# A change to a kernel

A Trainium2 kernel in raw Bass. Each change is traced through the code before it is run; then its result is given, and at the end why.

## The inputs

From the reference program:

~~~python
D_MODEL = 1024
BATCH = 1
SEQ = 512
DEPTH = 1
CHUNK = 64
Q_BLOCK = 128
A_HEADS = 8
A_HEAD_DIM = 64
A_WIDTH = A_HEADS * A_HEAD_DIM
B_HEADS = 8
B_Q_RANK = 256
B_KV_RANK = 128
B_NOPE = 64
B_ROPE = 32
B_V_DIM = 64
B_WIDTH = B_HEADS * B_V_DIM
ROPE_BASE = 10000.0
FFN_HIDDEN = 2816
NORM_EPS = 1e-6
NEG_INF = -1e30
IN_SIZES = (A_WIDTH, A_WIDTH, A_WIDTH, A_HEADS, B_Q_RANK, B_KV_RANK, B_ROPE, D_MODEL, D_MODEL)
IN_WIDTH = 3 * A_WIDTH + A_HEADS + B_Q_RANK + B_KV_RANK + B_ROPE + 2 * D_MODEL
NSA_HEADS = 16
NSA_KV_GROUPS = 2
NSA_HEADS_PER_GROUP = NSA_HEADS // NSA_KV_GROUPS
NSA_HEAD_DIM = 64
CMP_BLOCK = 32
CMP_STRIDE = 16
CMP_HIDDEN = 256
SLC_BLOCK = 64
SLC_TOPN = 16
WINDOW = 512
ROPE_THETA = 500000.0
ROPE_DIM = NSA_HEAD_DIM // 4
FORCED_SCORE = 1.0e4
RET_HEADS = 8
RET_KEY_DIM = 64
RET_VAL_DIM = 128
RET_CHUNK = 128
RET_ROPE_THETA = 10000.0
D_FF = 2816
EPS = 1e-6
GN_EPS = 1e-5
NEG_INF_2 = -1e30
NSA_Q_W = NSA_HEADS * NSA_HEAD_DIM
D_IN = sum(IN_WIDTHS)
def setup_inputs(seed=0):
    out = dict(first_inputs(seed))
    for name, value in second_inputs(seed + 1).items():
        if name != "x":
            out[name + "_2"] = value
    return out
def setup_inputs(seed=0):
    import zlib
    import numpy as np
    out = dict(_drawn_inputs(seed))
    spreads = {}
    factors = {'q_a_norm_g': 8.0,
     'kv_a_norm_g': 6.924,
     'b_gate': 8.0,
     'ffn1_norm_2': 5.867,
     'mix_norm_2': 4.389,
     'cmp_pos_emb_2': 52.201,
     'ret_gn_gain_2': 23.613,
     'ffn2_norm_2': 20.52,
     'final_norm_2': 22.416}
    for name, (base, spread) in spreads.items():
        noise = np.random.default_rng([zlib.crc32(name.encode()), seed]).standard_normal(out[name].shape)
        drawn = base * np.exp(spread * noise) if base else spread * noise
        out[name] = __import__('jax').numpy.asarray(drawn.astype(out[name].dtype))
    for name, factor in factors.items():
        out[name] = (out[name] * factor).astype(out[name].dtype)
    return out
~~~

## The kernel

This version passes the check below. Parts that the changes do not touch are left out, as marked.

~~~python
from contextlib import ExitStack
import numpy as np
import concourse.bass as bass
from concourse import mybir
P = 128
D = 1024
S = 512
KT = D // P
TB = S // P
FF = 2816
FT = FF // P
RING = 4
LOOKAHEAD = 2
CW = KT * P
# ... lines 15 to 17 left out
KOFF = [sum(S - P * j for j in range(b)) for b in range(TB + 1)]
# ... lines 19 to 27 left out
HALF_PI = float(np.float32(np.pi / 2))
SWAP16 = [(n + 16) % 32 for n in range(32)]
SWAP8 = [n + 8 if n < 8 else n - 8 if n < 16 else n for n in range(32)]
STAGES = [
# ... lines 32 to 38 stand in the diff
_n = 0
for _name, _count in STAGES:
    FIRST[_name] = _n
# ... lines 42 to 52 left out
def build_program(nc, stream, xt, cols, tables, rows, decays, pos, w2, out):
    top = ExitStack()
    with top:
        origin = -(-nc.sbuf_base // 32) * 32
        top.enter_context(nc.sbuf_tensor("arena", [P, (nc.sbuf_top - nc.sbuf_base) // 4 - 16], F32))
        def sb(name, shape, dt, at):
            assert origin + at + 4 * int(np.prod(shape[1:])) <= nc.sbuf_usable_end, name
            return nc.alloc_sbuf_tensor_at(name, shape, dt, offset=origin + at)
        def sem(name):
            return top.enter_context(nc.semaphore(name))
        K = 1024
        T2 = 2 * K
        w_raw = sb("w_raw", [P, 2, CW], F32, 0)
        w_hi = sb("w_hi", [P, RING, CW], F32R, 8 * K)
        w_lo = sb("w_lo", [P, RING, CW], F32R, 24 * K)
        x = sb("x", [P, KT, S], F32, 40 * K)
        xn_hi = sb("xn_hi", [P, KT, S], F32R, 56 * K)
        xn_lo = sb("xn_lo", [P, KT, S], F32R, 72 * K)
        ident = sb("ident", [P, P], F32, 88 * K)
# ... lines 72 to 77 left out
        small = sb("small", [P, 128], F32, 98 * K)
        w2_sb = sb("w2_sb", [P, 4, P], F32, 99 * K)
        A0 = 101 * K
# ... lines 81 to 87 left out
        hid = sb("hid", [P, 2, S], F32, A0 + 92 * K)
        banks = [top.enter_context(nc.psum_tensor(f"bank{b}", [P, S], F32)) for b in range(8)]
        loaded = [sem("w_loaded0"), sem("w_loaded1")]
        split_hi = sem("w_split_hi")
        split_lo = sem("w_split_lo")
        used = sem("chunks_used")
        consts_in = sem("consts_in")
        consts_made = sem("consts_made")
        x_in = [sem("x_in0"), sem("x_in1")]
        passed = sem("passed")
        stored = sem("stored")
# ... lines 99 to 101 left out
        def high_part(act, ring, slot):
            act.wait_ge(loaded[slot % 2], 32 * ring + 16 * (slot // 2 + 1))
            act.wait_ge(used, RING * ring + (slot + 1))
            nc.scalar.activation(w_hi[:, slot, :], w_raw[:, slot % 2, :], ACT.Copy).then_inc(split_hi, 1)
        def low_part(dve, ring, slot):
            dve.wait_ge(split_hi, RING * ring + (slot + 1))
            nc.vector.tensor_tensor(w_lo[:, slot, :], w_raw[:, slot % 2, :], w_hi[:, slot, :],
                                    ALU.subtract).then_inc(split_lo, 1)
        def ahead(part, eng, first, j, i=0, n=0):
            if n or first + j + LOOKAHEAD < CHUNKS:
                part(eng, *place(first, j + LOOKAHEAD, i, n))
        def apart(eng):
            eng.sem_inc(passed, 1)
        def finished(eng, first, j, i=0, n=0):
            ring, slot = place(first, j, i, n)
            eng.wait_ge(used, RING * ring + (slot + 1 + RING))
        def ready(pe, first, j, i=0, n=0):
            ring, slot = place(first, j, i, n)
            pe.wait_ge(split_lo, RING * ring + (slot + 1))
            return slot
# ... lines 122 to 125 left out
        def tile_chunk(slot, to, b_hi, b_lo, at=0, tiles=KT, normed=None):
            order = normed[1] if normed else list(range(tiles))
            for n, k in enumerate(order):
                if normed:
                    nc.tensor.wait_ge(normed[0][0], normed[0][1] - len(order) + n + 1)
                last = mm3(to, w_hi[:, slot, (at + k) * P:(at + k + 1) * P], w_lo[:, slot, (at + k) * P:(at + k + 1) * P],
                           b_hi[:, k, :], b_lo[:, k, :], n == 0, n == tiles - 1)
            return last
        norm_sems = {k: sem(f"norm_{k}") for k in ("squared", "summed", "root", "recip", "scaled", "hi", "lo", "low")}
        norms = dict.fromkeys(norm_sems, 0)
        def count_up(**added):
            before = dict(norms)
# ... lines 138 to 140 left out
        def norm(name, src, order, gain, source_done, bank, width, dst=None,
# ... lines 142 to 146 left out
            def act_part(act):
# ... lines 148 to 164 left out
            def pe_part(pe):
# ... lines 166 to 169 left out
            def dve_part(dve):
# ... lines 171 to 179 left out
            def pool_part(pool):
# ... lines 181 to 185 left out
            done = (s["lo"], b["lo"] + count) if dst else (s["scaled"], b["scaled"] + count)
            return act_part, pe_part, dve_part, pool_part, done
        ORDER = [7, 0, 1, 2, 3, 4, 5, 6]
        ffn_sems = {k: sem(f"ffn_{k}") for k in ("scaled", "silu", "product", "hi", "lo", "x")}
        ffns = [0]
        def feed_forward(name, factor, gain, source_done, order):
# ... lines 192 to 198 left out
            def pe_part(pe):
                slot = ready(pe, first_in, 0)
                pe.wait_ge(s["product"], b + 1)
                for n, k in enumerate(order):
# ... lines 203 to 209 left out
                    nc.tensor.matmul(banks[7][:], ones[:], sq[:, n % 2, :], start=n == 0, stop=n == KT - 1,
                                     skip_group_check=True).then_inc(m["summed"], 1)
# ... lines 212 to 238 left out
            def act_part(act):
# ... lines 240 to 265 left out
            def dve_part(dve):
# ... lines 267 to 296 left out
            def pool_part(pool):
                if first_one:
                    pool.sem_inc(s["lo"], 2)
# ... lines 300 to 314 left out
        def skip(eng):
# ... lines 316 to 335 left out
        def turns(eng, count, body):
# ... lines 337 to 339 left out
        def attention(name, start, q_raw, k_raw, v_raw, y, y_tile, scale, latent):
# ... lines 341 to 350 left out
            def pe_part(pe):
# ... lines 352 to 388 left out
                def gates(slot, tiles):
# ... lines 390 to 417 left out
            def act_part(act):
# ... lines 419 to 421 left out
                    act.sem_inc(s["gate"], 1)
# ... lines 423 to 447 left out
                def gate(i, j, n):
# ... lines 449 to 475 left out
            def dve_part(dve):
                begin(dve)
                dve.sem_inc(s["biased"], 4)
                dve.sem_inc(s["lo"], 2)
# ... lines 480 to 522 left out
            def pool_part(pool):
# ... lines 524 to 581 left out
        def copies_out(name, first, count, dst, normed=None):
            s = sem(f"{name}_copied")
            def act_part(act):
                with act.Fori(0, count // 4) as i:
                    for j in range(4):
                        ahead(high_part, act, first, j, i, 4)
            def pe_part(pe):
                with pe.Fori(0, count // 4) as i:
                    for j in range(4):
                        slot = ready(pe, first, j, i, 4)
                        pe.wait_ge(s, 4 * i + (j + 1))
                        tile_chunk(slot, banks[j][:], xn_hi, xn_lo, normed=normed if j == 0 else None
                                   ).then_inc(used, 1)
            def dve_part(dve):
                dve.sem_inc(s, 4)
                with dve.Fori(0, count // 4) as i:
                    for j in range(4):
                        ahead(low_part, dve, first, j, i, 4)
                        finished(dve, first, j, i, 4)
                        nc.vector.tensor_copy(dst[:, 4 * i + j, :], banks[j][:]).then_inc(s, 1)
            return act_part, pe_part, dve_part, skip, (s, count + 4)
        def mixer1(norm_done):
# ... lines 604 to 608 left out
            fv, ff, fc = FIRST["b1_v"], FIRST["b1_fk"], FIRST["b1_c"]
            def pe_part(pe):
# ... lines 611 to 650 left out
            def act_part(act):
# ... lines 652 to 668 left out
            def dve_part(dve):
# ... lines 670 to 691 left out
                nc.vector.tensor_tensor(lft_lo[:], banks[3][:, 0:32], lft_hi[:], ALU.subtract).then_inc(s["lft_lo"], 1)
# ... lines 693 to 700 left out
            def pool_part(pool):
# ... lines 702 to 707 left out
            u = {k: sem(f"b1_up_{k}") for k in ("copied", "v", "rope_dve", "rope_act", "kr_hi", "ready",
                                                "pos")}
            def up_pe(pe):
                pe.wait_ge(*att[4])
                for j in range(4):
                    slot = ready(pe, fu, j)
                    if j < 3:
                        for n in range(4 if j < 2 else 8):
# ... lines 716 to 724 left out
                            last.then_inc(u["ready"] if n < (3 if j < 2 else 7) else used, 1)
                    else:
# ... lines 727 to 730 left out
                        last.then_inc(used, 1)
            def up_act(act):
# ... lines 733 to 740 left out
                nc.scalar.activation(ks_hi[64:P, :], y1[64:P, 7, :], ACT.Copy).then_inc(u["kr_hi"], 1)
                ahead(high_part, act, fu, 3)
                act.wait_ge(u["copied"], 8)
                for g in range(8, 16):
                    if g < 15:
                        act.wait_ge(u["ready"], g - 1)
                    else:
                        finished(act, fu, 2)
                    nc.scalar.activation(mk[:, g - 8, :], banks[g % 4][:], ACT.Copy).then_inc(u["copied"], 1)
            def up_dve(dve):
# ... lines 751 to 769 left out
                for j in range(2):
                    ahead(low_part, dve, fu, j)
                    for n in range(4):
                        g = 4 * j + n
                        if n < 3:
                            dve.wait_ge(u["ready"], g + 1 - j)
# ... lines 776 to 778 left out
                    if j == 0:
# ... lines 780 to 784 left out
                        step(nc.vector.tensor_tensor(y1[r, 7, :], y1[r, 7, :], rope_c[r, :], ALU.mult))
                        step(nc.vector.tensor_tensor(y1[r, 7, :], y1[r, 7, :], rope_t[r, :], ALU.add))
                        step(nc.vector.tensor_copy(rope_c[96:P, :], rope_s[96:P, :]))
                ahead(low_part, dve, fu, 2)
                dve.wait_ge(u["copied"], 8)
                for b in range(2):
                    q = mq[r, 4 * b:4 * b + 4, :]
                    table = rope_c[r, :].rearrange("p (o s) -> p o s", o=1).to_broadcast([64, 4, S])
                    step(nc.vector.tensor_tensor(q, q, table, ALU.mult))
                dve.wait_ge(u["kr_hi"], 1)
                step(nc.vector.tensor_tensor(ks_lo[r, :], y1[r, 7, :], ks_hi[r, :], ALU.subtract))
                ahead(low_part, dve, fu, 3)
                finished(dve, fu, 3)
# ... lines 798 to 800 left out
                pool.wait_ge(*att[4])
                pool.dma_start(rope_i[64:P, :], pos.partition_broadcast(64)).then_inc(u["pos"], 16)
            up = (up_act, up_pe, up_dve, up_pool)
# ... lines 804 to 829 stand in the diff
                            last = tile_chunk(slot, banks[base + bank][:], y_hi, y_lo, at, tiles)
                            if at + tiles == KT:
                                last.then_inc(used, 1)
                with pe.Fori(0, 2) as i:
# ... lines 834 to 842 stand in the diff
                    act.wait_ge(*w)
                for _, _, _, raw, y_hi, _ in branches:
                    for k in range(raw.shape[1]):
                        nc.scalar.activation(y_hi[:, k, :], raw[:, k, :], ACT.Copy).then_inc(s["y_hi"], 1)
                if raw_gates:
                    with act.Fori(0, KT // 4) as i:
                        for t in range(4):
                            for g in range(2):
                                nc.scalar.activation(gate_tile(i, t, g), gate_tile(i, t, g), ACT.Sigmoid,
                                                     bias=col[:, bass.ds(i * 4 + (bias + g * KT + t), 1)]
                                                     ).then_inc(s["gate"], 1)
                with act.Fori(0, KT // turns) as i:
                    for t in range(turns):
# ... lines 856 to 867 stand in the diff
                    for j in range(4):
                        ahead(high_part, act, fo, j, i, 4)
            def dve_part(dve):
                for w in start:
                    dve.wait_ge(*w)
                dve.sem_inc(s["gated"], 4)
                tile = 0
# ... lines 875 to 888 stand in the diff
                                                    banks[4 * (t % 2) + 2 + g][:], ALU.mult).then_inc(s["gated"], 1)
                dve.sem_inc(s["x"], 4)
                with dve.Fori(0, 2) as i:
                    for j in range(4):
                        ahead(low_part, dve, fo, j, i, 4)
                        finished(dve, fo, j, i, 4)
                        nc.vector.tensor_tensor(x[:, 4 * i + j, :], x[:, 4 * i + j, :], banks[j][:],
                                                ALU.add).then_inc(s["x"], 1)
            def pool_part(pool):
# ... lines 898 to 910 stand in the diff
        m1_lo = sb("m1_lo", [P, KT, S], F32R, A0 + 16 * K)
        nsa_c = sb("nsa_c", [P, S], F32, A0)
        nsa_s = sb("nsa_s", [P, S], F32, A0 + 2 * K)
# ... lines 914 to 919 left out
        gates = sb("gates", [P, TB, 48], F32, A0 + 10 * K)
# ... lines 921 to 927 left out
        hidden_k = sb("hidden_k", [P, 2, 64], F32, A0 + 15 * K)
        hidden_v = sb("hidden_v", [P, 2, 2, P], F32, A0 + 16 * K)
        a_raw = sb("a_raw", [P, KT, S], F32, A0 + 16 * K)
        nqk = sb("nqk", [P, 12, S], F32, A0 + 32 * K)
        nv = sb("nv", [P, TB, 256], F32, A0 + 56 * K)
# ... lines 933 to 940 stand in the diff
        nk_hi = sb("nk_hi", [P, 2, S], F32R, A0 + 64 * K)
        nk_lo = sb("nk_lo", [P, 2, S], F32R, A0 + 68 * K)
        nvs_hi = sb("nvs_hi", [P, TB, 2, P], F32R, A0 + 72 * K)
# ... lines 944 to 951 left out
        c_top, c_total, c_inverse, nguard = (small[:, 32 + 8 * n:40 + 8 * n] for n in range(4))
# ... lines 953 to 972 left out
        m2_hi = sb("m2_hi", [P, KT, S], F32R, A0 + 80 * K)
        m2_lo = sb("m2_lo", [P, KT, S], F32R, A0)
        m2_temps = sb("m2_temps", [P, 2, 2, S], F32, A0 + 96 * K)
# ... lines 976 to 982 stand in the diff
                for tile in (nsa_c, nsa_s, ret_c, ret_s, cmp_c, cmp_s, cmp_add, cmp_keep):
                    n = int(np.prod(tile.shape[1:]))
                    to = tile[:].rearrange("p a b -> p (a b)") if len(tile.shape) == 3 else tile[:]
                    pool.dma_start(to, rows[:, at:at + n]).then_inc(t["tables"], 16)
# ... lines 987 to 993 stand in the diff
                return (fm, 2 * n + 1) if n < 8 else (fk, n - 8)
            def pe_part(pe):
                for j in range(2):
                    slot = ready(pe, fv, j)
                    for n in range(4):
                        k, w = 4 * j + n, slice(n * 256, (n + 1) * 256)
                        for tb in range(TB):
                            at = slice(tb * P, (tb + 1) * P)
                            last = mm3(banks[4 + tb][:, 0:256], xn_hi[:, k, at], xn_lo[:, k, at], w_hi[:, slot, w],
# ... lines 1003 to 1035 stand in the diff
                last.then_inc(t["gate_t"], 1)
                pe.wait_ge(t["gelu"], 4)
                for half in range(2):
                    last = nc.tensor.matmul(banks[0][:, 0:64], w2_sb[:, half, :], hidden_k[:, half, :],
                                            start=half == 0, stop=half == 1)
                last.then_inc(t["kv"], 1)
                for g in range(2):
                    for half in range(2):
                        last = nc.tensor.matmul(banks[1][:, g * P:(g + 1) * P], hidden_v[:, half, g, :],
                                                w2_sb[:, 2 + half, :], start=half == 0, stop=half == 1,
# ... lines 1046 to 1084 stand in the diff
                                nc.vector.tensor_tensor(blk[r, kv, 8 * a:8 * a + 8, 32 * g:32 * g + 31],
                                                        view[:, :, a:a + 31], emb, ALU.add).then_inc(t["blk"], 1)
                finished(dve, fv, 1)
                for tb in range(TB):
# ... lines 1089 to 1101 stand in the diff
                dve.wait_ge(t["kv"], 1)
                nc.vector.stream_shuffle(kc_sw[:], banks[0][:, 0:64], SWAP8).then_inc(t["kc"], 1)
                nc.vector.tensor_tensor(kc_raw[:], banks[0][:, 0:64], cmp_c[:], ALU.mult).then_inc(t["kc"], 1)
                dve.wait_ge(t["kc"], 1)
                nc.vector.tensor_tensor(kc_sw[:], kc_sw[:], cmp_s[:], ALU.mult).then_inc(t["kc"], 1)
                dve.wait_ge(t["kc"], 3)
                nc.vector.tensor_tensor(kc_raw[:], kc_raw[:], kc_sw[:], ALU.add).then_inc(t["kc"], 1)
                dve.wait_ge(t["kv"], 3)
                nc.vector.tensor_copy(vc_raw[:], banks[1][:, 0:256].rearrange("p (g d) -> p g d", g=2)
                                      ).then_inc(t["kc"], 1)
            def pool_part(pool):
                pool.wait_ge(*norm_done)
                nc.gpsimd.memset(blk[:], 0.0).then_inc(consts_made, 1)
# ... lines 1115 to 1133 stand in the diff
            s = {k: sem(f"nsa_{k}") for k in ("k_hi", "k_lo", "q_hi", "q_lo", "scored", "biased", "negated", "exp",
                                              "guard", "inverse", "scaled", "turned", "hi", "lo", "summed",
                                              "out", "c_scored", "c_dve", "c_exp", "c_turned", "c_hi", "c_lo", "r_swapped", "zero",
                                              "r_sines", "r_out", "r_done")}
            frqk = FIRST["b2_rqk"]
            units = [(0, 0), (0, 1), (1, 0), (1, 1)]
            def v_twice(g, m):
                return nv[:, :, bass.ds(g * 64 + 128 * m, 64)].rearrange("p t (o d) -> p t o d", o=1).to_broadcast(
# ... lines 1142 to 1150 left out
            def pe_part(pe):
# ... lines 1152 to 1157 left out
                with pe.Fori(0, 2) as g:
# ... lines 1159 to 1167 left out
                    def turn(i, u, kb):
                        pe.wait_ge(s["lo"], 16 * i + (4 * u + kb + 1))
# ... lines 1170 to 1176 left out
                    def values(i, u, kb):
                        j, m = units[u]
                        pe.wait_ge(s["lo"], 16 * i + (4 * u + kb + 3))
# ... lines 1180 to 1204 left out
                    def body(i, more, p):
                        for u in range(4):
# ... lines 1207 to 1217 left out
                            if u == 3:
                                last.then_inc(used, 1)
# ... lines 1220 to 1233 left out
            def act_part(act):
                begin(act)
                act.sem_inc(s["out"], 1)
                with act.Fori(0, 2) as g:
                    act.wait_ge(s["summed"], 72 * g + 9)
                    for m in range(2):
                        nc.scalar.activation(nk_hi[:, m, :], nqk[:, g + (8 + 2 * m), :], ACT.Copy).then_inc(s["k_hi"], 1)
                        nc.scalar.activation(twice(nvs_hi, m), v_twice(g, m),
                                             ACT.Copy).then_inc(s["k_hi"], 1)
                    nc.scalar.activation(vcs_hi[:], vc_raw[:, g, :], ACT.Copy).then_inc(s["k_hi"], 1)
                    nc.scalar.activation(kc_hi[:], kc_raw[:, bass.ds(g * 32, 32)], ACT.Copy).then_inc(s["k_hi"], 1)
# ... lines 1245 to 1296 left out
            def dve_part(dve):
                begin(dve)
                dve.sem_inc(s["biased"], 4)
                dve.sem_inc(s["lo"], 2)
# ... lines 1301 to 1306 left out
                with dve.Fori(0, 2) as g:
# ... lines 1308 to 1349 left out
                    add = cmp_add[:].rearrange("p (o t) n -> p o t n", o=1).to_broadcast([P, 2, TB, 32])
# ... lines 1351 to 1404 left out
            def pool_part(pool):
# ... lines 1406 to 1440 left out
        def retention(before):
# ... lines 1442 to 1478 left out
            def pe_part(pe):
# ... lines 1480 to 1522 left out
            def act_part(act):
# ... lines 1524 to 1526 left out
                act.sem_inc(s["gate"], 1)
# ... lines 1528 to 1569 left out
                    nc.scalar.activation(r_qk[:, tile, :], r_qk[:, tile, :], ACT.Silu).then_inc(s["gate"], 1)
            def dve_part(dve):
                begin(dve)
                dve.sem_inc(s["weighted"], 4)
                dve.sem_inc(s["done"], 1)
# ... lines 1575 to 1603 left out
            def pool_part(pool):
                begin(pool)
                pool.sem_inc(s["lo"], 4)
# ... lines 1607 to 1661 left out
        def _(sp):
            sp.dma_start(col[:], cols[:, P:2 * P]).then_inc(x_in[0], 16)
            for half in range(2):
                tiles = slice(4 * half, 4 * half + 4)
                sp.dma_start(x[:, tiles], xt.rearrange("p (k s) -> p k s", s=S)[:, tiles]).then_inc(x_in[half], 16)
            for slot in range(2):
                sp.dma_start(w_raw[:, slot, :], stream[slot]).then_inc(loaded[slot], 16)
            sp.dma_start(ident[:], cols[:, 0:P]).then_inc(consts_in, 16)
# ... lines 1670 to 1691 left out
        def _(pe):
            pe.sem_inc(used, RING)
# ... lines 1694 to 1700 left out
        def _(dve):
            nc.vector.memset(ones[:], 1.0).then_inc(consts_made, 1)
            for half in range(2):
                dve.wait_ge(x_in[half], (32, 16)[half])
# ... lines 1705 to 1717 left out
def _tiles(w):
    k, n = w.shape
    return w.reshape(k // P, P, n // P, P).transpose(2, 1, 0, 3).reshape(n // P, P, k)
def _token_major(w):
    k, n = w.shape
    per = CW // n
    return w.reshape(k // P // per, per, P, n).transpose(0, 2, 1, 3).reshape(-1, P, CW)
def _pad(w, n=P):
    return np.concatenate([w, np.zeros((w.shape[0], n - w.shape[1]), w.dtype)], 1)
# ... lines 1727 to 1730 left out
def pack_first(a):
# ... lines 1732 to 1740 left out
    gates = np.stack([_tiles(ga), _tiles(gb)], 1).reshape(-1, P, CW)
# ... lines 1742 to 1746 left out
def pack_cols(a):
# ... lines 1748 to 1755 left out
    cols[0:8, COLS["bf"]] = a["b_forget"].reshape(-1)
    half = np.float32(10000.0) ** (-np.arange(16, dtype=np.float32) / 16)
    cols[64:, COLS["freq"]] = np.tile(half, 4)
# ... lines 1759 to 1762 left out
    put("pos", a["cmp_pos_emb_2"][0].reshape(16, P).T)
    return np.concatenate([np.eye(P, dtype=np.float32), cols], 1)
def shape_tables():
# ... lines 1766 to 1769 left out
    return np.concatenate([cumul, tri, chunk], 1).astype(np.float32)
def _twice(w):
    return np.concatenate([w, w], 1)
def pack_second(a):
# ... lines 1774 to 1791 stand in the diff
    row = np.arange(P) % 64
    def rope(positions, freq, sign, rotated):
        angle = positions.astype(np.float32)[None, :] * freq[:, None]
# ... lines 1795 to 1804 left out
    rows = [*rope(tokens, *nsa), *rope(tokens, *ret), *rope(windows, *nsa),
            np.where(seen, 0.0, -1e30).reshape(P, P), seen.reshape(P, P)]
    return np.concatenate([r.astype(np.float32) for r in rows], 1)
# ... lines 1808 to 1833 left out
~~~

## The check

Each version is built for the chip and then run in the instruction-level simulator with its race detector on. The run must end, and the outputs must be finite and agree with the reference within bounds. A version can fail by a data race, a semaphore race, a deadlock, NaN or inf, wrong values, a read of memory that it has not written, or a refusal by the build. The simulator fills memory that was never written with NaN and refuses most reads of bytes that still belong to an earlier tile.

## Change 1, to the kernel above

~~~diff
--- before.py
+++ after.py
@@ -32,7 +32,7 @@
     ("b1_qk", 8), ("b1_c", 3), ("b1_fk", 1), ("b1_v", 4), ("b1_up", 4),
     ("b1_gates", 16), ("b1_merge", 8), ("b1_out", 8), ("f0_in", 2 * FT), ("f0_down", FT),
     ("f1_in", 2 * FT), ("f1_down", FT),
-    ("b2_cmp", 4), ("b2_v", 2), ("b2_g", 1), ("b2_w1_q", 16), ("b2_k", 4), ("b2_rqk", 8), ("b2_rv", 8),
+    ("b2_cmp", 2), ("b2_v", 2), ("b2_g", 1), ("b2_w1_q", 16), ("b2_k", 2), ("b2_rqk", 8), ("b2_rv", 8),
     ("b2_gr", 8), ("b2_merge", 32), ("b2_out", 8), ("f2_in", 2 * FT), ("f2_down", FT),
 ]
 FIRST = {}
@@ -804,26 +804,31 @@
             lat = attention("b1_b", [(u["rope_dve"], 18), (u["copied"], 16), (u["v"], 4)], mq, mk,
                             mv, y1, 4, 96.0 ** -0.5, True)
             return front, att, up, lat
+        merge_sems = {k: sem(f"merge_{k}") for k in ("y_hi", "y_lo", "gate", "gated", "sum", "hi", "lo", "x")}
+        merges = dict.fromkeys(("y", "gate", "gated", "sum", "hi", "lo", "x"), 0)
         def merge(name, start, m_hi, m_lo, temps, branches, per, bias, raw_gates=None):
             def gate_tile(i, t, g):
                 return raw_gates[g][:, i * turns + t, :] if raw_gates else temps[:, t % 2, g, :]
             gate_chunks = 0 if raw_gates else 2
-            s = {k: sem(f"{name}_merge_{k}") for k in ("y_hi", "y_lo", "gate", "gated", "sum", "hi", "lo", "x")}
+            s, c0 = merge_sems, dict(merges)
             fm, fo = FIRST[f"{name}_merge"], FIRST[f"{name}_out"]
             turns = 4 if per == 1 else 2
             N = per * turns
             ny = sum(b[3].shape[1] for b in branches)
+            for k, n in (("y", ny), ("gate", 2 * KT), ("gated", 2 * KT + 4), ("sum", KT), ("hi", KT), ("lo", KT + 2),
+                         ("x", KT + 4)):
+                merges[k] += n
             def pe_part(pe):
                 for w in start:
                     pe.wait_ge(*w)
                 with pe.Fori(0, KT // turns) as i:
                     for t in range(turns):
                         base = 4 * (t % 2)
-                        pe.wait_ge(s["gated"], 2 * turns * i + 2 * (t + 1))
+                        pe.wait_ge(s["gated"], 2 * turns * i + (2 * (t + 1) + c0["gated"]))
                         for g in range(gate_chunks):
                             slot = ready(pe, fm, per * t + g, i, N)
                             tile_chunk(slot, banks[base + g][:], xn_hi, xn_lo).then_inc(used, 1)
-                        pe.wait_ge(s["y_lo"], ny)
+                        pe.wait_ge(s["y_lo"], c0["y"] + ny)
                         for chunk, at, bank, raw, y_hi, y_lo in branches:
                             tiles = raw.shape[1]
                             slot = ready(pe, fm, per * t + chunk, i, N)
@@ -834,9 +839,9 @@
                     for j in range(4):
                         slot = ready(pe, fo, j, i, 4)
                         if j == 0:
-                            pe.wait_ge(s["lo"], KT + 2)
-                            pe.wait_ge(s["gated"], 2 * KT + 4)
-                        pe.wait_ge(s["x"], 4 * i + (j + 1))
+                            pe.wait_ge(s["lo"], c0["lo"] + KT + 2)
+                            pe.wait_ge(s["gated"], c0["gated"] + 2 * KT + 4)
+                        pe.wait_ge(s["x"], 4 * i + (j + 1 + c0["x"]))
                         tile_chunk(slot, banks[j][:], m_hi, m_lo).then_inc(used, 1)
             def act_part(act):
                 for w in start:
@@ -856,12 +861,12 @@
                         for g in range(gate_chunks):
                             ahead(high_part, act, fm, per * t + g, i, N)
                             finished(act, fm, per * t + g, i, N)
-                            act.wait_ge(s["lo"], turns * i + (t + 1))
+                            act.wait_ge(s["lo"], turns * i + (t + 1 + c0["lo"]))
                             nc.scalar.activation(gate_tile(i, t, g), banks[4 * (t % 2) + g][:],
                                                  ACT.Sigmoid).then_inc(s["gate"], 1)
                         for c in range(gate_chunks, per):
                             ahead(high_part, act, fm, per * t + c, i, N)
-                        act.wait_ge(s["sum"], turns * i + (t + 1))
+                        act.wait_ge(s["sum"], turns * i + (t + 1 + c0["sum"]))
                         nc.scalar.activation(m_hi[:, i * turns + t, :], gate_tile(i, t, 0),
                                              ACT.Copy).then_inc(s["hi"], 1)
                 with act.Fori(0, 2) as i:
@@ -875,14 +880,14 @@
                 for _, _, _, raw, y_hi, y_lo in branches:
                     for k in range(raw.shape[1]):
                         tile += 1
-                        dve.wait_ge(s["y_hi"], tile)
+                        dve.wait_ge(s["y_hi"], c0["y"] + tile)
                         nc.vector.tensor_tensor(y_lo[:, k, :], raw[:, k, :], y_hi[:, k, :],
                                                 ALU.subtract).then_inc(s["y_lo"], 1)
                 with dve.Fori(0, KT // turns) as i:
                     for t in range(turns):
                         for c in range(per):
                             ahead(low_part, dve, fm, per * t + c, i, N)
-                        dve.wait_ge(s["gate"], 2 * turns * i + 2 * (t + 1))
+                        dve.wait_ge(s["gate"], 2 * turns * i + (2 * (t + 1) + c0["gate"]))
                         finished(dve, fm, per * t + per - 1, i, N)
                         for g in range(2):
                             nc.vector.tensor_tensor(gate_tile(i, t, g), gate_tile(i, t, g),
@@ -898,13 +903,13 @@
                 pool.sem_inc(s["lo"], 2)
                 with pool.Fori(0, KT // turns) as i:
                     for t in range(turns):
-                        pool.wait_ge(s["gated"], 2 * turns * i + 2 * (t + 1) + 4)
+                        pool.wait_ge(s["gated"], 2 * turns * i + (2 * (t + 1) + 4 + c0["gated"]))
                         nc.gpsimd.tensor_tensor(gate_tile(i, t, 0), gate_tile(i, t, 0), gate_tile(i, t, 1),
                                                 ALU.add).then_inc(s["sum"], 1)
-                        pool.wait_ge(s["hi"], turns * i + (t + 1))
+                        pool.wait_ge(s["hi"], turns * i + (t + 1 + c0["hi"]))
                         nc.gpsimd.tensor_tensor(m_lo[:, i * turns + t, :], gate_tile(i, t, 0),
                                                 m_hi[:, i * turns + t, :], ALU.subtract).then_inc(s["lo"], 1)
-            return act_part, pe_part, dve_part, pool_part, (s["x"], 5)
+            return act_part, pe_part, dve_part, pool_part, (s["x"], c0["x"] + 5)
         y1_hi = sb("y1_hi", [P, KT, S], F32R, W0)
         y1_lo = sb("y1_lo", [P, KT, S], F32R, A0 + 52 * K)
         m1_hi = sb("m1_hi", [P, KT, S], F32R, A0 + 32 * K)
@@ -933,8 +938,9 @@
         swapped = sb("swapped", [P, 2, S], F32, A0 + 92 * K)
         ck = sb("ck", [P, 4, S], F32, A0 + 60 * K)
         blk = sb("blk", [P, 2, 16, 64], F32, A0 + 68 * K)
-        blk_hi = sb("blk_hi", [P, 2, 16, 64], F32R, A0 + 76 * K)
-        blk_lo = sb("blk_lo", [P, 2, 16, 64], F32R, A0 + 84 * K)
+        blk_parts = sb("blk_parts", [P, 2, 16, 2, 64], F32R, A0 + 76 * K)
+        pre = sb("pre", [P, 2, 256], F32, A0 + 98 * K)
+        fold = small[:, 64:128]
         gate_fm = sb("gate_fm", [P, S], F32, A0 + 96 * K)
         nq_hi = sb("nq_hi", [P, 2, S], F32R, A0 + 60 * K)
         nq_lo = sb("nq_lo", [P, 2, S], F32R, A0)
@@ -976,7 +982,8 @@
         def mixer2(n_mix2, x_done):
             norm_done = n_mix2[4]
             t = {k: sem(f"b2_{k}") for k in ("tables", "v", "gate", "gate_t", "gates", "blk", "hi", "lo", "hid",
-                                             "gelu", "kv", "kc", "pad")}
+                                             "gelu", "kv", "kc", "pad", "pre")}
+            k_twice = sem("b2_k_twice")
             def tables_in(pool):
                 pool.wait_ge(*x_done)
                 at = 0
@@ -987,7 +994,28 @@
                     at += n
             parts.append((skip, skip, skip, tables_in))
             parts.append(n_mix2)
-            cmp = copies_out("b2_cmp", FIRST["b2_cmp"], 4, ck, (norm_done, ORDER))
+            fc = FIRST["b2_cmp"]
+            ck_copied = sem("b2_ck_copied")
+            ck_done = (ck_copied, 6)
+            def cmp_pe(pe):
+                for kv in range(2):
+                    slot = ready(pe, fc, kv)
+                    tile_chunk(slot, banks[kv][:], xn_hi, xn_lo, normed=(norm_done, ORDER) if kv == 0 else None
+                               ).then_inc(used, 1)
+            def cmp_act(act):
+                for kv in range(2):
+                    ahead(high_part, act, fc, kv)
+                for kv in range(2):
+                    finished(act, fc, kv)
+                    for half in range(2):
+                        r, other = (slice(64 * h, 64 * h + 64) for h in (half, 1 - half))
+                        nc.scalar.activation(ck[r, 2 * kv + 1, :], banks[kv][other, :], ACT.Copy).then_inc(ck_copied, 1)
+            def cmp_dve(dve):
+                for kv in range(2):
+                    ahead(low_part, dve, fc, kv)
+                    finished(dve, fc, kv)
+                    nc.vector.tensor_copy(ck[:, 2 * kv, :], banks[kv][:]).then_inc(ck_copied, 1)
+            cmp = (cmp_act, cmp_pe, cmp_dve, skip)
             fv, fg, fm, fk = (FIRST[f"b2_{n}"] for n in ("v", "g", "w1_q", "k"))
             q = {k: sem(f"b2_q_{k}") for k in ("swapped", "sines", "out", "done")}
             def place_of(n):
@@ -1003,33 +1031,41 @@
                                        w_lo[:, slot, w], k == 0, k == KT - 1)
                     last.then_inc(used, 1)
                 slot = ready(pe, fg, 0)
-                pe.wait_ge(*cmp[4])
+                pe.wait_ge(*ck_done)
                 tile_chunk(slot, banks[0][:], xn_hi, xn_lo).then_inc(used, 1)
                 pe.wait_ge(t["gate"], 1)
                 pe.wait_ge(t["v"], 4)
+                def folded(kv):
+                    pe.wait_ge(t["hid"], kv + 1)
+                    for half in range(2):
+                        last = nc.tensor.matmul(banks[6 + kv][:, 64 * half:64 * half + 64],
+                                                pre[:, kv, half * P:(half + 1) * P], fold, start=True, stop=True,
+                                                skip_group_check=True)
+                    last.then_inc(t["pre"], 1)
                 for c in range(8):
-                    kv, half, part = c // 4, c % 4 // 2, c % 2
-                    slot_1, slot_q = ready(pe, fm, 2 * c), ready(pe, fm, 2 * c + 1)
-                    if c % 4 == 0:
+                    kv, part = c // 4, c % 4
+                    slot = ready(pe, fm, 2 * c)
+                    if part == 0:
                         pe.wait_ge(t["lo"], kv + 1)
+                    for n in range(4):
+                        k, w = 4 * part + n, slice(n * 256, (n + 1) * 256)
+                        both = blk_parts[:, kv, k].rearrange("p t n -> p (t n)")
+                        nc.tensor.matmul(banks[4 + kv][:, 0:256], both, w_hi[:, slot, w], start=k == 0, stop=False,
+                                         skip_group_check=True)
+                        last = nc.tensor.matmul(banks[4 + kv][:, 0:256], both, w_lo[:, slot, w], start=False,
+                                                stop=k == 15, skip_group_check=True)
+                    last.then_inc(used, 1)
+                    slot = ready(pe, fm, 2 * c + 1)
                     pe.wait_ge(q["out"], c + 1)
-                    for n in range(8):
-                        k, w = 8 * part + n, slice(n * P, (n + 1) * P)
-                        hidden_in = [banks[4 + c // 2][:, 0:64], blk_hi[:, kv, k, :], blk_lo[:, kv, k, :]]
-                        q_in = [banks[c % 4][:], xn_hi[:, n, :], xn_lo[:, n, :]]
-                        for m, (a, b) in enumerate(((w_hi, 1), (w_hi, 2), (w_lo, 1))):
-                            last_1 = nc.tensor.matmul(hidden_in[0], a[:, slot_1, w], hidden_in[b], start=k + m == 0,
-                                                      stop=k == 15 and m == 2, skip_group_check=True)
-                            last_q = nc.tensor.matmul(q_in[0], a[:, slot_q, w], q_in[b], start=n + m == 0,
-                                                      stop=n == 7 and m == 2, skip_group_check=True)
-                            if n == 7 and m == 2:
-                                last_1.then_inc(used, 1)
-                                last_q.then_inc(used, 1)
-                for n in range(8, 12):
+                    tile_chunk(slot, banks[c % 4][:], xn_hi, xn_lo).then_inc(used, 1)
+                    if c == 4:
+                        folded(0)
+                for n in range(8, 10):
                     slot = ready(pe, *place_of(n))
                     pe.wait_ge(q["out"], n + 1)
                     tile_chunk(slot, banks[n % 4][:], xn_hi, xn_lo).then_inc(used, 1)
-                pe.wait_ge(q["out"], 12 + 4)
+                folded(1)
+                pe.wait_ge(q["out"], 10 + 4)
                 for tb in range(TB):
                     last = nc.tensor.transpose(banks[2][:, 48 * tb:48 * tb + 48], gate_fm[0:48, tb * P:(tb + 1) * P],
                                                ident[0:48, 0:48])
@@ -1046,39 +1082,43 @@
                                                 skip_group_check=True)
                     last.then_inc(t["kv"], 1)
             def act_part(act):
+                def gelus(kv):
+                    act.wait_ge(t["pre"], kv + 1)
+                    for half in range(2):
+                        before = banks[6 + kv][:, 64 * half:64 * half + 64]
+                        if kv == 0:
+                            nc.scalar.activation(hidden_k[:, half, :], before, ACT.Gelu_apprx_tanh
+                                                 ).then_inc(t["gelu"], 1)
+                        else:
+                            nc.scalar.activation(
+                                hidden_v[:, half].rearrange("p g (f n) -> p g f n", f=4),
+                                before.rearrange("p (g o n) -> p g o n", g=2, o=1).to_broadcast([P, 2, 4, 32]),
+                                ACT.Gelu_apprx_tanh).then_inc(t["gelu"], 1)
                 for j in range(2):
                     ahead(high_part, act, fv, j)
                     act.wait_ge(t["blk"], 8 * (j + 1))
-                    nc.scalar.activation(blk_hi[:, j], blk[:, j], ACT.Copy).then_inc(t["hi"], 1)
+                    nc.scalar.activation(blk_parts[:, j, :, 0, :], blk[:, j], ACT.Copy).then_inc(t["hi"], 1)
                 ahead(high_part, act, fg, 0)
                 finished(act, fg, 0)
                 nc.scalar.activation(gate_fm[0:48, :], banks[0][0:48, :], ACT.Sigmoid).then_inc(t["gate"], 1)
                 for c in range(8):
                     ahead(high_part, act, fm, 2 * c)
                     ahead(high_part, act, fm, 2 * c + 1)
-                    if c % 2:
-                        finished(act, fm, 2 * c)
-                        half = c % 4 // 2
-                        pre = banks[4 + c // 2][:, 0:64]
-                        if c < 4:
-                            nc.scalar.activation(hidden_k[:, half, :], pre, ACT.Gelu_apprx_tanh).then_inc(t["gelu"], 1)
-                        else:
-                            nc.scalar.activation(
-                                hidden_v[:, half].rearrange("p g (f n) -> p g f n", f=4),
-                                pre.rearrange("p (g o n) -> p g o n", g=2, o=1).to_broadcast([P, 2, 4, 32]),
-                                ACT.Gelu_apprx_tanh).then_inc(t["gelu"], 1)
-                for j in range(4):
+                    if c == 5:
+                        gelus(0)
+                for j in range(2):
                     ahead(high_part, act, fk, j)
+                gelus(1)
             def dve_part(dve):
                 dve.sem_inc(q["out"], 4)
-                dve.wait_ge(*cmp[4])
+                dve.wait_ge(*ck_done)
                 dve.wait_ge(consts_made, 3)
                 for kv in range(2):
                     ahead(low_part, dve, fv, kv)
                     for g in range(2):
                         for half in range(2):
                             r = slice(64 * half, 64 * half + 64)
-                            view = ck[r, 2 * kv + g, :].rearrange("p (n k two) -> p two k n", k=8, two=2)[:, half]
+                            view = ck[r, 2 * kv + (g != half), :].rearrange("p (n k two) -> p two k n", k=8, two=2)[:, half]
                             for a in range(2):
                                 at = COLS["pos"] + 8 * a
                                 emb = col[r, at:at + 8].rearrange("p (k o) -> p k o", o=1).to_broadcast([64, 8, 31])
@@ -1089,13 +1129,23 @@
                     nc.vector.tensor_copy(nv[:, tb, :], banks[4 + tb][:, 0:256]).then_inc(t["v"], 1)
                 ahead(low_part, dve, fg, 0)
                 dve.wait_ge(t["tables"], 128)
-                for n in range(12):
+                nc.vector.tensor_tensor(fold, ident[:, 0:64], ident[:, 64:P], ALU.add)
+                for n in range(10):
                     for c in ((2 * n, 2 * n + 1) if n < 8 else (n - 8,)):
                         ahead(low_part, dve, fm if n < 8 else fk, c)
                     finished(dve, *place_of(n))
+                    if n in (3, 7):
+                        nc.vector.tensor_copy(pre[:, n // 4, :], banks[4 + n // 4][:, 0:256]).then_inc(t["hid"], 1)
                     dve.wait_ge(q["done"], n + 1)
                     nc.vector.stream_shuffle(swapped[:, n % 2, :], banks[n % 4][:], SWAP8).then_inc(q["swapped"], 1)
-                    nc.vector.tensor_tensor(nqk[:, n, :], banks[n % 4][:], nsa_c[:], ALU.mult).then_inc(q["out"], 1)
+                    if n < 8:
+                        nc.vector.tensor_tensor(nqk[:, n, :], banks[n % 4][:], nsa_c[:], ALU.mult).then_inc(q["out"], 1)
+                    else:
+                        for g in range(2):
+                            r = slice(64 * g, 64 * g + 64)
+                            last = nc.vector.tensor_tensor(nqk[r, 2 * n - 8 + g, :], banks[n % 4][r, :], nsa_c[r, :],
+                                                           ALU.mult)
+                        last.then_inc(q["out"], 1)
                 dve.wait_ge(t["gate_t"], 1)
                 nc.vector.tensor_copy(gates[:], banks[2][:, 0:192].rearrange("p (t h) -> p t h", t=TB)
                                       ).then_inc(t["gates"], 1)
@@ -1115,19 +1165,30 @@
                 pool.sem_inc(q["done"], 2)
                 for kv in range(2):
                     pool.wait_ge(t["hi"], kv + 1)
-                    nc.gpsimd.tensor_tensor(blk_lo[:, kv], blk[:, kv], blk_hi[:, kv], ALU.subtract).then_inc(t["lo"], 1)
-                for n in range(12):
+                    nc.gpsimd.tensor_tensor(blk_parts[:, kv, :, 1, :], blk[:, kv], blk_parts[:, kv, :, 0, :],
+                                            ALU.subtract).then_inc(t["lo"], 1)
+                for n in range(10):
                     pool.wait_ge(q["swapped"], n + 1)
                     nc.gpsimd.tensor_tensor(swapped[:, n % 2, :], swapped[:, n % 2, :], nsa_s[:],
                                             ALU.mult).then_inc(q["sines"], 1)
                     pool.wait_ge(q["out"], n + 5)
                     pool.wait_ge(q["sines"], n + 1)
-                    nc.gpsimd.tensor_tensor(nqk[:, n, :], nqk[:, n, :], swapped[:, n % 2, :],
-                                            ALU.add).then_inc(q["done"], 1)
+                    if n < 8:
+                        nc.gpsimd.tensor_tensor(nqk[:, n, :], nqk[:, n, :], swapped[:, n % 2, :],
+                                                ALU.add).then_inc(q["done"], 1)
+                        continue
+                    for g in range(2):
+                        r, tile = slice(64 * g, 64 * g + 64), 2 * n - 8 + g
+                        nc.gpsimd.tensor_tensor(nqk[r, tile, :], nqk[r, tile, :], swapped[r, n % 2, :],
+                                                ALU.add).then_inc(q["done"], 1)
+                    for g in range(2):
+                        r, other, tile = slice(64 * g, 64 * g + 64), slice(64 - 64 * g, P - 64 * g), 2 * n - 8 + g
+                        pool.wait_ge(q["done"], 10 + 2 * (n - 8) + g + 1)
+                        pool.dma_start(nqk[other, tile, :], nqk[r, tile, :]).then_inc(k_twice, 16)
                 pool.wait_ge(t["kc"], 5)
                 nc.gpsimd.memset(cpad[:], 0.0).then_inc(t["pad"], 1)
             prepare = (act_part, pe_part, dve_part, pool_part)
-            nsa_out = sparse_attention([(t["kc"], 5), (t["pad"], 1), (t["v"], 4), (t["gates"], 1), (q["done"], 14)])
+            nsa_out = sparse_attention([(t["kc"], 5), (t["pad"], 1), (t["v"], 4), (t["gates"], 1), (q["done"], 14), (k_twice, 64)])
             ret = retention([nsa_out[4], nsa_out[5]])
             return [cmp, prepare, nsa_out, *ret]
         def sparse_attention(start):
@@ -1774,18 +1835,14 @@
     w = a["w_in_2"][0]
     at = np.cumsum([0, D, P, P, P, P, P, P, 48, S, S, D, D, D, D])
     (q, kc, vc, ks, vs, kw, vw, g, rq, rk, rv, rg, ga, gr) = (w[:, i:j] for i, j in zip(at[:-1], at[1:]))
-    def groups(w):
-        return np.concatenate([_twice(w[:, :64]), _twice(w[:, 64:])], 1)
     order = np.concatenate([np.arange(0, 16), np.arange(32, 48), np.arange(16, 32), np.arange(48, 64)])
     order = (64 * np.arange(8)[:, None] + order).reshape(-1)
     merge = np.stack([_tiles(ga), _tiles(gr), _tiles(a["w_branch_nsa_2"][0]), _tiles(a["w_branch_ret_2"][0])], 1)
-    def hidden(w):
-        return _tiles(w).reshape(2, P, 2, CW).transpose(0, 2, 1, 3).reshape(4, P, CW)
-    w1 = np.concatenate([hidden(a["cmp_k_w1_2"][0]), hidden(a["cmp_v_w1_2"][0])])
+    w1 = np.concatenate([_token_major(a["cmp_k_w1_2"][0]), _token_major(a["cmp_v_w1_2"][0])])
     w1_q = np.stack([w1, _tiles(q)], 1).reshape(-1, P, CW)
     return [_gate_up(a["ffn1_w_gate_2"][0], a["ffn1_w_up_2"][0]), a["ffn1_w_down_2"][0].reshape(FT, P, CW),
-            _tiles(groups(kc)), _tiles(groups(vc)), _token_major(np.concatenate([vs, vw], 1)), _tiles(_pad(g)),
-            w1_q, _tiles(groups(ks)), _tiles(groups(kw)), _tiles(rq[:, order]), _tiles(rk[:, order]), _token_major(rv[:, :S]),
+            _tiles(kc), _tiles(vc), _token_major(np.concatenate([vs, vw], 1)), _tiles(_pad(g)),
+            w1_q, _tiles(ks), _tiles(kw), _tiles(rq[:, order]), _tiles(rk[:, order]), _token_major(rv[:, :S]),
             _token_major(rv[:, S:]), _tiles(rg), merge.reshape(-1, P, CW), _tiles(a["w_out_2"][0]),
             _gate_up(a["ffn2_w_gate_2"][0], a["ffn2_w_up_2"][0]), a["ffn2_w_down_2"][0].reshape(FT, P, CW)]
 def second_tables():
~~~

### Trace

1. Inventory, in diff order.
- `STAGES`: `b2_cmp` 4→2, `b2_k` 4→2.
- `merge`: shared `merge_sems` with offsets `c0`, advanced in `merges`; the returned wait is `c0["x"] + 5`.
- SBUF: `blk_parts` at A0+76K, `pre` at A0+98K, `fold` = `small[:, 64:128]`.
- `cmp_pe/act/dve`: banks 0 and 1, `ck`, `ck_copied`, `ck_done` = 6.
- `pe_part`: `folded`, banks 4+kv and 6+kv, `t["hid"]`, `t["pre"]`, ten q/k tiles instead of twelve.
- `act_part`: `gelus`.
- `dve_part`: the `ck` index, `fold`, `pre`, half-partition writes of `nqk`.
- `pool_part`: `blk_parts` low part, half adds, four DMAs on `k_twice`; `start` gains `(k_twice, 64)`.
- Packing: `_token_major` for w1; `_tiles(kc)`, `_tiles(ks)` and the like without `groups`.

2. Do packing and stage counts match? kc is 1024x128, so `_tiles` gives one chunk; kc and vc make 2, ks and kw make 2. w1 is 2048x256, `per` = 4, which gives 4 chunks per kv and 8 in all; stacked with 8 q tiles they make 16. Chunk `part` holds row tiles 4*part to 4*part+3, each 256 wide, which is what `k, w = 4 * part + n, slice(n * 256, ...)` reads. The total falls by 4, one full ring, so slots return to their old places from `b2_rqk` on. The SP loop is left out.

3. Do the merge offsets equal the real increments? gated: `sem_inc 4` + 16 = 20 = 2*KT+4. x: 4+8 = 12. lo: 2+8 = 10. sum and hi: 8 each. gate: 16 in either form. y: one per raw tile, ny. Could a later merge meet an earlier wait? Each semaphore has one incrementing engine: ACT for y_hi, gate and hi, DVE for y_lo, gated and x, Pool for sum and lo. A threshold therefore names one increment, provided DVE and Pool know their first-merge increments complete before the second merge's `sem_inc`s. With c0["gated"] = 20, the second merge's PE waits 22 at t=0, covered by its `sem_inc 4`. The offsets hold if the calls are traced in execution order; the calls themselves are left out.

4. SBUF overlap. `blk_parts` is 2*16*2*64*4 = 16 KiB, 76K to 92K, exactly the two removed tiles. `swapped` is 92K to 96K, `gate_fm` 96K to 98K, `pre` 98K to 100K. `m2_temps` reaches that range only in the later merge. `fold` lies past `nguard`, which ends at column 64. Other names for these bytes are in lines left out.

5. cmp flow. PE writes bank 0 (after the norm) and bank 1. ACT runs `ahead` for fc+2 and fc+3, which need fc-2 and fc-1 used, both earlier; then `finished`. DVE prepares the same chunks in turn. Increments: ACT 4, DVE 2, total 6, and both waiters ask for all 6. No wait falls on a partial sum shared by two engines.

6. Do two engines meet in a PSUM bank? ACT reads `banks[kv][other, :]` and DVE reads `banks[kv][:]`, both released by the same `used` count, with nothing between them. The Trainium skill, on PSUM, says that reads against reads in one bank and quadrant collide on the chip too. This is a real hazard in silicon. No byte is written by either, so it is not a conflict of data; whether the simulator's detector counts read with read is not shown. PE reuses bank 0 only after `ck_done`.

7. `ck` indices. Tile 2kv holds group 0 in rows 0-63 and group 1 in 64-127; tile 2kv+1 is swapped. `2 * kv + (g != half)`: g=1, half=0 reads tile 1 rows 0-63, group 1; g=0, half=1 reads tile 1 rows 64-127, group 0; equal pairs read tile 0. All four are right, and all rows are written.

8. Hidden matmul. `both` is [P,128], windows hi then lo; output bank 4+kv is 128x256 fp32, 1 KiB. Rows 0-63 get hi*(w_hi+w_lo), rows 64-127 get lo*(same). PE waits `t["lo"]` at parts 0, and Pool waited `t["hi"]`. One start at k=0, then accumulation; the q chunks go to banks 0-3, so nothing clears bits in between. `fold[p, m]` is 1 where p%64 = m, so `pre.T @ fold` sums hi and lo. Two `start=True` groups share bank 6 at disjoint columns; each is a single matmul, so the clearing of bits loses nothing.

9. Who orders `fold`? DVE writes it without an increment, and PE reads it after `t["hid"]`, attached to a later DVE copy. The Trainium skill gives the Vector queue as strict FIFO, and the later copy at n=3 completes several instructions afterwards. `ident` came in by an early DMA that the earlier PE stages must use; the direct wait on DVE is not printed.

10. Deadlock around `folded(0)`. PE at c=4 has used fm+8 and fm+9 and waits hid 1. DVE at n=3 runs low parts for fm+8 and fm+9, waits fm+7 used, then copies `pre`: this needs nothing after c=3. ACT at c=5 prepares fm+12 and fm+13 (fm+8 and fm+9 used), then waits pre 1. Last: DVE n=7 gives hid 2; PE runs n=8 and 9, then `folded(1)`; ACT runs its fk `ahead` calls before `gelus(1)`. Gelu reaches 4. No cycle.

11. Bank reuse. Bank 4 held v and PE waited `t["v"]` 4; banks 6 and 7 likewise. c=4 needs q out 5, which is DVE n=0 after its initial 4. Final out is 14, matching `10 + 4`.

12. k tiles. n=8 writes tiles 8 and 9, n=9 writes 10 and 11, g in rows 64g, matching `g + (8 + 2 * m)`. q done: 2+8 = 10, then 11, 12, 13, 14; the DMA waits are 11, 12, 13, 14. DVE at n=8 waits 9, reached after Pool n=6; at n=9 it waits 10, after Pool n=7, freeing `swapped` slot 1. Each DMA copies to the untouched half; four times 16 = 64, waited only in total, so sharing one semaphore is harmless. `start` carries it; the body of `begin` is left out.

13. Operands. Pool touches only SBUF. Each DVE add or multiply here has inputs in the same quadrant or one from PSUM. ACT shifts 64 partitions with one input. The DMAs are SBUF to SBUF with no cast.

14. Weighing. No certain fault appears. The leading risk is the unordered ACT and DVE read of banks 0 and 1 in step 6, which would be met first and count as a race if read pairs are checked. Next come the unincremented `fold` write and unseen users of its bytes. The riskiest new access by data is the half copy of `nqk`, closed by `(k_twice, 64)`. The forecast is a pass with moderate confidence.

Verdict before the run: it passes the check (chance of passing: 66 in 100).

### Result

The version failed with a data race.

~~~text
PsumBankConflict: PSUM bank conflict (core 0): Activation READ(bank0) and the earlier DVE READ(bank0) both use PSUM bank 0, partitions 64-95, and nothing orders them: the earlier instruction is DVE instruction #766 and engine Activation is only synchronized with DVE instructions through #764.
Prior Instruction I-10539 : DVE TensorCopy wait:S[chunks_used]>=189 out=[dt.float32@ck_127_set:[[2048, 128], [1, 512]]] in=[dt.float32@bank0_set:[[512, 128], [1, 512]]]  update:S[b2_ck_copied]++1
Current Instruction I-1467 : ACT Activation wait:S[chunks_used]>=189 out=[dt.float32@ck_127_set+512:[[2048, 64], [1, 512]]] in=[dt.float32@bank0_set+32768:[[512, 64], [1, 512]], 0, 1, 0] func=ActivationFunctionType.Copy  update:S[b2_ck_copied]++1
~~~

## Trying a fix

Step 6 found this: DVE #766, the straight copy of bank 0, and the first ACT half copy, input offset 32768, both wait only for chunks_used 189, and ACT knows DVE through #764. ACT must wait for DVE's copy; bank 1 at kv = 1 needs the same.

~~~diff
--- before.py
+++ after.py
@@ -997,5 +997,6 @@
             fc = FIRST["b2_cmp"]
             ck_copied = sem("b2_ck_copied")
-            ck_done = (ck_copied, 6)
+            ck_straight = sem("b2_ck_straight")
+            ck_done = (ck_copied, 4)
             def cmp_pe(pe):
                 for kv in range(2):
@@ -1008,4 +1009,5 @@
                 for kv in range(2):
                     finished(act, fc, kv)
+                    act.wait_ge(ck_straight, kv + 1)
                     for half in range(2):
                         r, other = (slice(64 * h, 64 * h + 64) for h in (half, 1 - half))
@@ -1015,5 +1017,5 @@
                     ahead(low_part, dve, fc, kv)
                     finished(dve, fc, kv)
-                    nc.vector.tensor_copy(ck[:, 2 * kv, :], banks[kv][:]).then_inc(ck_copied, 1)
+                    nc.vector.tensor_copy(ck[:, 2 * kv, :], banks[kv][:]).then_inc(ck_straight, 1)
             cmp = (cmp_act, cmp_pe, cmp_dve, skip)
             fv, fg, fm, fk = (FIRST[f"b2_{n}"] for n in ("v", "g", "w1_q", "k"))
~~~

Each ACT pair now follows DVE's copy of its bank. Only ACT raises ck_copied, to 4, after having waited for ck_straight 2, so ck_done covers both engines' copies. ACT prepares both weight chunks before waiting, and DVE's copies need nothing from ACT beyond them, so no cycle arises. One more semaphore is small against those that merge released. Hidden faults may remain in the unincremented fold write, left-out users of pre or fold bytes, and the changed values. Chance of passing: 77 in 100.

The patched version passed the check.

The run confirms that the bank conflict is gone and that no further fault shows; the patched version was not run on a chip. The patch cures the fault: each ACT pair reads its bank only after DVE's copy of it. It gives up the overlap of the two engines' reads of one bank, and nothing else of the change. The wait at `kv` = 1 was not tested alone. No other printed place needs the same mend.

## Why change 1 failed

The rule that decides the case is in the Trainium skill's page on PSUM: ScalarE and VectorE accesses to one bank and quadrant must be kept apart, reads included. Before the change `copies_out` protected these lines: its `act_part` only ran `ahead`, and DVE alone read `banks[j]`.

The hazard is real on the chip: when the two reads overlap in time, that page measured this pairing raising `PSUM_COLLISION`, with colliding readers mostly getting wrong data.

The trace in hindsight. Step 6 found the exact pair and then failed to count it: "whether the simulator's detector counts read with read is not shown", and "No byte is written by either, so it is not a conflict of data". The check reported this PSUM bank conflict as a data race, and the step had itself cited the rule that covers two reads. With both engines released by one `used` count, the fault was provable from the printed code.

Step 14 repeated the error by making the race conditional and forecasting a pass, although it ranked this place first. Step 5 checked the chunk waits and the total of `ck_done`, and neither orders the two readers of the bank against each other.

The unincremented `fold` write raised in step 9 remains in the patched version, which passes with it. The other counts recomputed here, among them the `q["done"]` waits of 11 to 14 and the 64 on `k_twice`, hold.

To carry over. When a change makes ACT and DVE both access one PSUM bank, look for an order between the two engines on every shared 32-partition quadrant. Two reads conflict there just as a read and a write do.
